# A change to a kernel

A Trainium2 kernel in raw Bass. Each change is traced through the code before it is run; then its result is given, and at the end why.

## The inputs

From the reference program:

~~~python
D_MODEL = 1024
BATCH = 1
SEQ = 256
DEPTH = 2
N_MIXERS = 2
N_REC_LAYERS = (DEPTH + 1) // 2
N_ATT_LAYERS = DEPTH // 2
EPS = 1e-6
D_RNN = D_MODEL
RG_BLOCKS = 4
RG_BW = D_RNN // RG_BLOCKS
CONV_W = 4
RG_C = 8.0
H_ATT = 16
D_QK = 64
D_V = 64
D_LAT = 128
H_IDX = 8
D_IDX = 64
TOPK_MAX = 256
Q_BLOCK = 128
ATT_SCALE = D_QK ** -0.5
IDX_W_SCALE = (H_IDX ** -0.5) * (D_IDX ** -0.5)
ATT_IN_SPLITS = [H_ATT * D_QK,
                 H_ATT * D_QK + D_LAT,
                 H_ATT * D_QK + D_LAT + H_IDX * D_IDX,
                 H_ATT * D_QK + D_LAT + H_IDX * D_IDX + D_IDX]
ATT_IN_DIM = ATT_IN_SPLITS[-1] + H_IDX
NUM_BUCKETS = 32
MAX_DISTANCE = 128
MAX_EXACT = NUM_BUCKETS // 2
D_FF = 4 * D_MODEL
DEPTH_2 = 1
GRID_W = 64
CTX_LEN = 256
D_BRANCH = D_MODEL // 2
NA_HEAD_DIM = 64
NA_HEADS = D_BRANCH // NA_HEAD_DIM
WIN_ROWS = 8
WIN_COLS = 16
Q_COLS = 16
BAND_COLS = min(Q_COLS + WIN_COLS, GRID_W)
SHORT_CONV_W = 3
CONF_CONV_W = 31
N_BRANCH = 3
NEG_INF = -1e30
def setup_inputs(seed=0):
    out = dict(first_inputs(seed))
    for name, value in second_inputs(seed + 1).items():
        if name != "x":
            out[name + "_2"] = value
    return out
def setup_inputs(seed=0):
    import zlib
    import numpy as np
    out = dict(_drawn_inputs(seed))
    spreads = {}
    factors = {'rec_b_a': 8.0,
     'rec_b_x': 8.0,
     'att_kv_norm_g': 7.488,
     'ctx_2': 2.742,
     'q_norm_g_2': 8.0,
     'k_norm_g_2': 8.0,
     'rpb_2': 52.912,
     'conv_conf_b_2': 8.0,
     'ln_conf_g_2': 5.851,
     'ln_conf_b_2': 25.811}
    for name, (base, spread) in spreads.items():
        noise = np.random.default_rng([zlib.crc32(name.encode()), seed]).standard_normal(out[name].shape)
        drawn = base * np.exp(spread * noise) if base else spread * noise
        out[name] = __import__('jax').numpy.asarray(drawn.astype(out[name].dtype))
    for name, factor in factors.items():
        out[name] = (out[name] * factor).astype(out[name].dtype)
    return out
~~~

## The kernel

This version passes the check below. Parts that the changes do not touch are left out, as marked.

~~~python
from contextlib import ExitStack
import numpy as np
import concourse.bass as bass
from concourse import mybir
F32 = mybir.dt.float32
F32R = mybir.dt.float32r
ACT = mybir.ActivationFunctionType
ALU = mybir.AluOpType
P = 128
S = 256
D = 1024
DT = D // P
# ... lines 13 to 15 left out
QB = S // P
# ... lines 17 to 20 left out
H_IDX, D_IDX = 8, 64
# ... lines 22 to 28 left out
BT = DB // P
# ... lines 30 to 38 left out
STAGES = [("xr", 2), ("gate", 4), ("up0", 16), ("down0", 16),
# ... lines 40 to 49 left out
NUNITS = dict(STAGES)
# ... lines 51 to 57 left out
NR = 4
# ... lines 59 to 61 left out
F0 = {}
_u = 0
for _n, _c in FILLS:
    F0[_n] = _u
# ... lines 66 to 86 left out
    def wait(self, n=None):
# ... lines 88 to 91 left out
def quads(eng, u0, u1, body):
    u = u0
    while u < u1 and (u % 4 or u < 4):
        body(u // 4, u % 4)
        u += 1
    full = (u1 - u) // 4
    if full >= 2:
        with eng.Fori(u // 4, u // 4 + full) as q:
            for r in range(4):
                body(q, r)
        u += 4 * full
    while u < u1:
        body(u // 4, u % 4)
        u += 1
def build(nc, w, plain_w, ada_w, x_in, ctx_in, cond_in, cols_in, wi_in, relb_in, rpb_in, c_ident, c_caus, c_oh, c_grp, c_grpT, c_col,
          rel_scratch, out):
    with ExitStack() as ctx:
        def sb(name, shape, dt=F32, scope=ctx):
            return scope.enter_context(nc.sbuf_tensor(name, shape, dt))
        def sem(name):
            return ctx.enter_context(nc.semaphore(name))
# ... lines 113 to 119 left out
        ones = sb("ones", [P, P])
# ... lines 121 to 123 left out
        R = sb("R", [P, 2, S])
        rctx = sb("rctx", [P, S])
        sqt = sb("sqt", [P, 2, S])
# ... lines 127 to 139 left out
        hch = sb("hch", [P, DT, S], F32R)
        hcl = sb("hcl", [P, DT, S], F32R)
# ... lines 142 to 185 left out
        cx = sb("cx", [P, DT, S])
# ... lines 187 to 194 left out
        with ExitStack() as room:
            ci = sb("ci", [P, 6, S], F32, room)
            qT = sb("qT", [P, DT, S], F32, room)
            kT = sb("kT", [P, DT, S], F32, room)
            V = sb("V", [P, QB, D], F32, room)
# ... lines 200 to 217 left out
            den = sb("den", [P, 2, 4], F32, room)
            rden = sb("rden", [P, 2, 4], F32, room)
        bank = [ctx.enter_context(nc.psum_tensor(f"bank{i}", [P, 512], F32)) for i in range(8)]
        LOGIT = (bank[4], bank[5])
# ... lines 222 to 234 stand in the diff
            conf_root conf_normed conf_act short_conv yb_ready ya_ready yc_ready ys_hi ys_lo merged_ready
            merged_hi merged_lo out_ready out_stored borders_ready borders5_ready""".split()
        S_ = {n: sem(n) for n in names}
# ... lines 238 to 246 left out
        def two(b):
            return b[:, :].rearrange("p (a n) -> p a n", a=2)
        def x5(t):
            return (bb if t < BT else bc)[:, t % BT]
        block = ctx.enter_context(nc.Block())
# ... lines 252 to 257 stand in the diff
        def _(sp):
            def load_x(j):
                sp.dma_start(x[:, 2 * j:2 * j + 2], x_in[:, 2 * j:2 * j + 2]).then_inc(s_x[j], 16)
            def load_plain(n):
# ... lines 262 to 297 left out
        def _(pool):
            ch = Chain(pool, S_["pool_chain"])
            G = nc.gpsimd
            G.memset(ones[:], 1.0).then_inc(S_["ones_ready"], 1)
            G.memset(eps[:], EPS).then_inc(S_["ones_ready"], 1)
            G.memset(eps2[:], EPS * EPS).then_inc(S_["ones_ready"], 1)
            G.memset(xr[:, :, 0:CONV_W - 1], 0.0).then_inc(S_["borders_ready"], 1)
# ... lines 305 to 311 left out
            def load_ada_beside(q, r, u0):
                if isinstance(q, int):
                    n = q * 4 + r - u0
                    load_ada({0: 6, 1: 7, 14: 14, 15: 15}[n])
                elif r % 2:
                    q0, a = u0 // 4 + 1, r // 2
                    pool.wait_ge(S_["ada_used"], q * 2 + (8 + a - 2 * q0 - 1))
# ... lines 319 to 325 stand in the diff
                ins = G.tensor_tensor(dst, dst, t, ALU.add)
                if last:
                    ins.then_inc(S_["squares_summed"], 1)
                else:
                    ch.link(ins)
            def squares_by_pair(src, k, ready, after=None):
                zero_acc(k)
                for j in range(4):
                    ready(j)
                    add_squares(src[:, 2 * j:2 * j + 2], sqt[:], acc[:], j == 3)
                    if after:
                        after(j)
            def squares_by_tile(k, f0, before=None, after=None):
                zero_acc(k)
                for m in range(DT):
                    if before:
                        before(m)
                    pool.wait_ge(S_["bank_emptied"], f0 + m + 1)
                    add_squares(x[:, m], sqt[:, 0], acc[:, m % 2], m == DT - 1)
                    if after:
                        after(m)
            squares_by_pair(x, 0, lambda j: pool.wait_ge(s_x[j], 16))
# ... lines 348 to 354 left out
            for h in range(2):
                for n in (2 * h, 2 * h + 1):
                    t2 = slice(2 * n, 2 * n + 2)
                    pool.wait_ge(S_["rg_bank_read"], 8 * h + 4 + 2 * (n % 2) + 2)
                    G.tensor_tensor(iu[:, t2], iu[:, t2], xc[:, t2], ALU.mult).then_inc(S_["ixc_ready"], 1)
                for n in (2 * h, 2 * h + 1):
                    t2 = slice(2 * n, 2 * n + 2)
                    pool.wait_ge(S_["decay_ready"], 2 * n + 2)
                    G.tensor_tensor(a2[:, t2], ra[:, t2], ra[:, t2], ALU.mult).then_inc(S_["a2_ready"], 1)
            squares_by_pair(x, 1, lambda j: pool.wait_ge(S_["bank_emptied"], F0["rec_out"] + j + 1),
                            after=lambda j: load_ada(2 + j))
            def mlp_squares(name):
                u0, f0 = U0["up" + name], F0["up" + name]
                def square(q, r):
                    pool.wait_ge(S_["bank_emptied"], q * 4 + (r + 1 - u0 + f0))
                    G.tensor_tensor(sqb[:, r % 2], tq[:, r % 2], tq[:, r % 2], ALU.mult).then_inc(S_["h_square"], 1)
                    if name == "0":
                        load_ada_beside(q, r, u0)
                quads(pool, u0, u0 + NUNITS["up" + name], square)
            pool.wait_ge(S_["chunk_used"], 2 * U0["up0"])
            pool.dma_start(cx[:], ctx_in).then_inc(S_["ctx_loaded"], 16)
            mlp_squares("0")
            def load_ada_down(m):
                for i in ADA_DOWN[m]:
                    if i + 2 < ADA_M:
                        load_ada(i + 2)
            def load_rel_bias(m):
                p0 = m * RCOPY
                pool.dma_start(relB[p0:p0 + RCOPY], bass.AP(tensor=rel_scratch.tensor, offset=P - 1 - p0,
# ... lines 384 to 397 stand in the diff
            squares_by_pair(x, 4, lambda j: pool.wait_ge(S_["bank_emptied"], F0["att_out"] + j + 1))
            mlp_squares("1")
            def scale_ctx(m):
                if m == 0:
                    pool.wait_ge(S_["rstd_ready"], 3)
                G.tensor_tensor(cx[:, m], cx[:, m], rctx[:], ALU.mult).then_inc(S_["ctx_scaled"], 1)
            squares_by_tile(5, F0["down1"], scale_ctx)
# ... lines 405 to 417 left out
            def mask_bias(h):
                pool.wait_ge(s_bl[h % 2], 64 * (h // 2 + 1))
                G.tensor_tensor(bl[:, h % 2, :, 0:S], bl[:, h % 2, :, 0:S], wide(colm[:]), ALU.add)\
                    .then_inc(S_["bias2_ready"], 1)
            G.memset(bl[:, :, :, S:2 * S], 0.0).then_inc(S_["borders5_ready"], 1)
            load_bias(0)
            load_bias(1)
            G.memset(cvp[:, :, 0:1], 0.0).then_inc(S_["borders5_ready"], 1)
            G.memset(cvp[:, :, S + 1:S + 2], 0.0).then_inc(S_["borders5_ready"], 1)
            G.memset(up[:, :, 0:CC_W // 2], 0.0).then_inc(S_["borders5_ready"], 1)
            G.memset(up[:, :, S + CC_W // 2:], 0.0).then_inc(S_["borders5_ready"], 1)
            for i, (src, name) in enumerate(((kk[:, :, S:2 * S], "ck"), (kk[:, :, 0:S], "k"), (q2[:], "q2"))):
                pool.wait_ge(S_["bank_emptied"], F0[name] + 2)
                G.tensor_tensor(qsq[i][:], src, src, ALU.mult).then_inc(S_["qk_squared"], 1)
# ... lines 432 to 440 left out
            G.tensor_tensor(bb[:], bb[:], bc[:], ALU.mult).then_inc(S_["yb_ready"], 1)
            pool.wait_ge(S_["outs2_copied"], NG2 // 2)
            G.tensor_tensor(oT[:], oT[:], za[:], ALU.mult).then_inc(S_["ya_ready"], 1)
            pool.wait_ge(S_["conf_centred"], 1)
            G.tensor_tensor(ca[:], cu[:], cu[:], ALU.mult).then_inc(S_["conf_squared"], 1)
        @block.tensor
        def _(pe):
            mmul = nc.tensor.matmul
            def acc3(dst, slot, off, rh, rlo, start, stop):
# ... lines 450 to 452 left out
                return mmul(dst, lo, rh, start=False, stop=stop)
            def chunk_ready(q, r, c):
                pe.wait_ge(S_["w_lo_ready"], q * 8 + 2 * r + c + 1)
            def emptied(n, s="bank_emptied"):
                if not (isinstance(n, int) and n < 2):
                    pe.wait_ge(S_[s], n - 1)
            def gemm(u0, n, f0, rhs, parity=None, banks=(0, 1), s="bank_emptied", first_wait=None, free=None):
                def unit(q, r):
                    par = (r - u0 + f0) % 2
                    b = bank[banks[par]]
                    if free is not None:
                        free(q * 4 + r - u0)
                    else:
                        emptied(q * 4 + (r - u0 + f0), s)
                    for c in range(2):
                        chunk_ready(q, r, c)
                        for k in range(DT):
                            if first_wait is not None and c == 0 and isinstance(q, int) and q * 4 + r == u0:
                                first_wait(k)
                            mm = acc3(b[:, c * S:(c + 1) * S], (2 * r + c) % 4, k * P, *rhs(k), k == 0, k == DT - 1)
                        mm.then_inc(S_["chunk_used"], 1)
                quads(pe, u0, u0 + n, unit)
            def stage(name, rhs, skip=0, n=None, **kw):
                n = NUNITS[name] - skip if n is None else n
                gemm(U0[name] + skip, n, F0[name] + skip, rhs, **kw)
            def xs(k):
# ... lines 479 to 486 stand in the diff
                mmul(TURN[:, 0:S], ones[:], acc[:, 1], start=False, stop=True).then_inc(S_["sum_in_psum"], 1)
            def plain_gemm(name, unit, f, rhs, first_wait=None):
                b = bank[f % 2]
                if f >= 2:
                    pe.wait_ge(S_["bank_emptied"], f - 1)
                for c in range(2):
                    n = N0[name] + 2 * unit + c
                    pe.wait_ge(s_plain[n % NR], 16 * (n // NR + 1))
                    for k in range(DT):
                        if first_wait is not None and c == 0:
                            first_wait(k)
                        mm = mmul(b[:, c * S:(c + 1) * S], plain[:, n % NR, k * P:(k + 1) * P], rhs(k),
                                  start=k == 0, stop=k == DT - 1)
                    mm.then_inc(S_["plain_used"], 1)
            def block_gates(h):
                for i in range(2):
                    n = N0[f"w_ax{h}"] + i
                    pe.wait_ge(s_plain[n % NR], 16 * (n // NR + 1))
                    for e in range(2):
# ... lines 506 to 510 left out
                        for m in range(2):
                            for k in range(2):
                                w0 = (e * 4 + m * 2 + k) * P
                                mm = mmul(bank[2 + b][:, m * S:(m + 1) * S], plain[:, n % NR, w0:w0 + P],
                                          xc[:, 2 * blk + k], start=k == 0, stop=k == 1)
                    mm.then_inc(S_["plain_used"], 1)
# ... lines 517 to 521 left out
            mmul(bank[4][0:H1, 0:RLEN], relb[:], reloh[:], start=True, stop=True).then_inc(S_["rel_psum"], 1)
# ... lines 523 to 532 left out
            def mlp(name, i, ks):
                base = (8, 24)[i]
                stage("up" + name, xs, n=1, first_wait=lambda k: pe.wait_ge(S_["x_lo_ready"], base + k + 1))
                square_sum(ks)
                stage("up" + name, xs, skip=1)
                u0, f0 = U0["down" + name], F0["down" + name]
                def unit(q, r):
                    half = (r - u0) % 2
                    par = ((r - u0) // 2 + f0) % 2
                    b = bank[par]
                    if half == 0:
                        pe.wait_ge(S_["bank_emptied"], q * 2 + ((r - u0) // 2 + f0 - 1))
                    for c in range(2):
                        chunk_ready(q, r, c)
                        for k in range(8):
                            kt = 16 * half + 8 * c + k
                            if isinstance(q, int) and q * 4 + r - u0 < 2:
                                pe.wait_ge(S_["h_lo"], 16 * i + kt // 2 + 1)
# ... lines 551 to 559 stand in the diff
            stage("lat", xs, n=1, first_wait=lambda k: pe.wait_ge(S_["x_lo_ready"], 16 + k + 1))
            square_sum(3)
            stage("lat", xs, skip=1)
            pe.wait_ge(S_["wi_lo"], 1)
            for k in range(DT):
                mmul(OUTB[0:2 * H_IDX, 0:S], wihl[:, k], xh[:, k], start=k == 0, stop=False)
                mm = mmul(OUTB[0:2 * H_IDX, 0:S], wihl[:, k], xl[:, k], start=False, stop=k == DT - 1)
            mm.then_inc(S_["wi_psum"], 1)
            pe.wait_ge(S_["c_square"], 1)
            pe.wait_ge(S_["root_ready"], 4)
            mmul(TURN[:, 0:S], ones[:], csq[:], start=True, stop=True).then_inc(S_["c_sum"], 1)
            def dots(g):
# ... lines 572 to 575 left out
                for i in range(2):
                    mm = mmul(LOGIT[g % 2][:, i * nk:(i + 1) * nk], ci[lo:lo + 64, 1 + 2 * j + i, b * P:(b + 1) * P],
                              ci[lo:lo + 64, 5, 0:nk], start=True, stop=True)
                mm.then_inc(S_["dots_full"], 1)
            pe.wait_ge(S_["bank_emptied"], F0["lat"] + 3)
            for j in range(4):
                dots(2 * j)
                if j == 0:
                    pe.wait_ge(S_["wi_rows"], 1)
                    pe.wait_ge(S_["consts_loaded"], 16)
                    for b in range(QB):
                        for i in range(2):
                            mm = mmul(OUTB[:, S + b * H_IDX:S + (b + 1) * H_IDX], wit[:, b * P:(b + 1) * P],
                                      ident[0:2 * H_IDX, i * H_IDX:(i + 1) * H_IDX], start=i == 0, stop=i == 1)
                    mm.then_inc(S_["wi_cols"], 1)
                dots(2 * j + 1)
# ... lines 592 to 602 stand in the diff
            sl = (2 * u + 1) % 4
# ... lines 604 to 610 stand in the diff
                    mmul(dst, cnl[:, tok], wh, start=False, stop=False)
                    mm = mmul(dst, cnh[:, tok], wl, start=False, stop=True)
                    if 2 * b + hf < 3:
                        mm.then_inc(S_["v_full"], 1)
            mm.then_inc(S_["chunk_used"], 1)
            def logits(g):
                b, t0, nt, nk = GROUPS[g]
# ... lines 618 to 620 left out
                am = amask[:, b * P:b * P + nk].unsqueeze(1).to_broadcast([P, nt, nk])
                for e in range(2):
                    mmul(PAIR[g % 2][e][:, 0:nt * nk].rearrange("p (i k) -> p i k", i=nt), identr[:], am,
                         start=True, stop=False)
                for i in range(nt):
                    for e in range(2):
                        lo = 64 * e
                        mm = mmul(PAIR[g % 2][e][:, i * nk:(i + 1) * nk], qT[lo:lo + 64, t0 + i, b * P:(b + 1) * P],
                                  kT[lo:lo + 64, t0 + i, 0:nk], start=False, stop=i == nt - 1)
                mm.then_inc(S_["logits_full"], 1)
            def turn(src, depth, ready, copied, done, g):
                pe.wait_ge(S_[ready], g + 1)
                if g:
                    pe.wait_ge(S_[copied], g)
                for i in range(4):
                    mm = nc.tensor.transpose(TURN[:, i * P:(i + 1) * P], src[:, g % depth, i * P:(i + 1) * P], ident[:])
                mm.then_inc(S_[done], 1)
# ... lines 638 to 650 stand in the diff
            pe.wait_ge(S_["kv_emptied"], 4)
            pe.wait_ge(S_["c_root"], 1)
            for g in range(NG + 3):
                if g == 1:
                    pe.wait_ge(S_["kv_emptied"], 8)
                if g < NG:
                    logits(g)
                if 2 <= g < NG + 2:
                    turn(pt, 3, "probs_ready", "turned_copied", "probs_turned", g - 2)
                if g >= 3:
                    outs(g - 3)
            pe.wait_ge(S_["outs_lo"], NG)
# ... lines 663 to 666 left out
            mmul(OUTB[:, 0:S], ones[:], h5_acc, start=True, stop=True).then_inc(S_["h5_sum"], 1)
            square_sum(5)
            stage("ck", hcs, skip=1)
            def values(name, rh, rlo, unit):
                u, f0 = U0[name] + unit, F0[name]
                if unit == 0:
                    pe.wait_ge(S_["bank_emptied"], f0)
                for c in range(2):
                    chunk_ready(0, 0, 2 * u + c)
                    sl = (2 * u + c) % 4
                    for i in range(2):
                        k = 4 * unit + 2 * c + i
                        wh, wl = whi[:, sl, i * 512:(i + 1) * 512], wlo[:, sl, i * 512:(i + 1) * 512]
                        for b in range(QB):
                            tok = slice(b * P, (b + 1) * P)
# ... lines 682 to 684 left out
                            mm = mmul(dst, rlo[:, k, tok], wh, start=False, stop=k == DT - 1)
                    mm.then_inc(S_["chunk_used"], 1)
# ... lines 687 to 693 left out
            for j in range(12):
                if j % 4 == 0:
                    pe.wait_ge(S_["qk_squared"], j // 4 + 1)
                mm = mmul(OUTB[0:24, 0:S], grp[:, j], qsq[j // 4][:, j % 4], start=j == 0, stop=j == 11)
            mm.then_inc(S_["qk_sums"], 1)
            stage("ca", xs, n=1)
            pe.wait_ge(S_["qk_rstd"], 1)
            for i in range(6):
                if i >= 2:
                    pe.wait_ge(S_["qk_normed"], i - 1)
                for e in range(2):
                    dst = bank[2 + i % 2][:, e * S:(e + 1) * S]
                    mm = mmul(dst, grpT[:, 2 * i + e], rqi, start=True, stop=True)
                mm.then_inc(S_["qk_spread"], 1)
# ... lines 708 to 717 left out
            def outs2(p):
# ... lines 719 to 722 left out
                for kb in range(4):
                    for e in range(2):
                        mm = mmul(OUTB[64 * e:64 * e + 64, 0:P], vv[:, kb, t * P + 64 * e:t * P + 64 * e + 64],
                                  pT2[:, e, kb * P:(kb + 1) * P], start=kb == 0, stop=kb == 3)
                mm.then_inc(S_["outs2_full"], 1)
# ... lines 728 to 749 left out
            for t in range(BT):
                mm = mmul(TURN[:, 0:S], ones[:], cu[:, t], start=t == 0, stop=t == BT - 1)
# ... lines 752 to 755 left out
            for t in range(BT):
                mm = mmul(OUTB[:, 0:S], ones[:], ca[:, t], start=t == 0, stop=t == BT - 1)
            mm.then_inc(S_["conf_var"], 1)
            gemm(U0["gates"] + 7, 5, G0["gates"] + 7, xs, banks=(2, 3), s="act_bank_emptied")
            for i, name in enumerate(("out_a", "out_b", "out_c")):
                pe.wait_ge(S_["ys_lo"], i + 1)
                for j in range(4):
                    emptied(F0[name] + j)
                    C = 2 * U0[name] + j
                    chunk_ready(0, 0, C)
                    for m in range(2):
                        for k in range(BT):
                            mm = acc3(bank[(F0[name] + j) % 2][:, m * S:(m + 1) * S], C % 4, (m * BT + k) * P,
                                      xh[:, YS[i] + k], xl[:, YS[i] + k], k == 0, k == BT - 1)
                    mm.then_inc(S_["chunk_used"], 1)
            def free_out(j):
                if j < 2:
                    pe.wait_ge(S_["bank_emptied"], F0["w_o2"] + j - 1)
# ... lines 774 to 779 left out
        def _(act):
            A = nc.scalar.activation
            ch = Chain(act, S_["act_chain"])
            def split_chunk(q, c):
# ... lines 784 to 787 left out
                A(whi[:, sl], raw[:, sl], ACT.Copy).then_inc(S_["w_hi_ready"], 1)
# ... lines 789 to 798 left out
            def x_hi(t, g):
                A(xh[:, t], x[:, t], ACT.Copy, scale=col(g, t)).then_inc(S_["x_hi_ready"], 1)
            def root(k):
                act.wait_ge(S_["sum_in_psum"], k + 1)
                if k:
                    act.wait_ge(S_["rstd_ready"], k)
                A(rt[:], TURN[:, 0:S], ACT.Sqrt, bias=eps[:], scale=1.0 / D).then_inc(S_["root_ready"], 1)
# ... lines 806 to 809 left out
            for t in range(DT):
                act.wait_ge(s_x[t // 2], 16)
                A(gate[:, t], x[:, t], ACT.Copy, scale=col("g_mix0", t)).then_inc(S_["xg_ready"], 1)
# ... lines 813 to 817 left out
            A(lamt[:, 2], lamt[:, 1], ACT.Ln, bias=ones[:, 0:1]).then_inc(S_["lam_parts"], 1)
            A(lamt[:, 3], col("lam", 0, 8), ACT.Relu, scale=-1.0).then_inc(S_["lam_parts"], 1)
            root(0)
            split(0, 1)
            def gelu(j):
                act.wait_ge(S_["bank_emptied"], F0["gate"] + j + 1)
                A(gate[:, 2 * j:2 * j + 2], gate[:, 2 * j:2 * j + 2], ACT.Gelu_apprx_tanh).then_inc(S_["gate_ready"], 1)
# ... lines 825 to 836 left out
            def decays(h):
                ch.wait()
                for t in range(4 * h, 4 * h + 4):
                    A(ra[:, t], ra[:, t], ACT.Exp, scale=lamt[:, 5, t:t + 1]).then_inc(S_["decay_ready"], 1)
            def rg_root(n):
                act.wait_ge(S_["one_minus_a2"], n + 1)
                A(a2[:, 2 * n:2 * n + 2], tv[:, 2 * n:2 * n + 2], ACT.Sqrt).then_inc(S_["rg_scale"], 1)
            act.wait_ge(S_["cond_loaded"], 16)
            A(cond[:], cond[:], ACT.Silu).then_inc(S_["cond_ready"], 1)
# ... lines 846 to 860 left out
            gelu(2)
            split(1, 2)
            gelu(3)
            for j in range(4):
# ... lines 865 to 870 stand in the diff
                    first = isinstance(q, int) and q * 4 + r == u0
                    for c in range(2 if first else 3, 5):
                        split_chunk(q, 2 * r + c)
                    if first:
                        root(k)
                    act.wait_ge(S_["bank_emptied"], q * 4 + (r + 1 - u0 + f0))
                    act.wait_ge(S_["ones_ready"], 3)
                    A(hhi[:, bass.ds(q * 8 + 2 * (r - u0), 2)], tq[:, r % 2], ACT.Square).then_inc(S_["h_hi"], 1)
# ... lines 879 to 885 stand in the diff
                    act.wait_ge(S_["bank_emptied"], F0["down" + name] + m + 1)
                    if g_next:
                        x_hi(m, g_next)
                    if name == "1":
                        act.wait_ge(S_["ctx_modulated"], m + 1)
                        A(hch[:, m], cx[:, m], ACT.Copy).then_inc(S_["ctx_hi"], 1)
            mlp("0", 1, "g_mix1", 0)
            act.wait_ge(S_["wi_loaded"], 16)
            A(wihl[:, :, 0:H_IDX], wiw[:], ACT.Copy).then_inc(S_["wi_hi"], 1)
# ... lines 895 to 897 left out
            A(identr[:], ident[:], ACT.Copy).then_inc(S_["identr_ready"], 1)
# ... lines 899 to 901 left out
            A(crt[:], TURN[:, 0:S], ACT.Sqrt, bias=eps[:], scale=1.0 / LAT).then_inc(S_["c_root"], 1)
            for g in range(8):
# ... lines 904 to 909 left out
                A(rl[:, g % 2, 0:2 * n], LOGIT[g % 2][:, 0:2 * n], ACT.Relu).then_inc(S_["dots_relu"], 1)
                if g == 1:
                    act.wait_ge(S_["c_normed"], 1)
                    A(cnh[:], cn[:], ACT.Copy).then_inc(S_["c_hi"], 1)
            ahead(U0["ukuv"])
            for j in range(4):
                if j < 3:
# ... lines 917 to 929 stand in the diff
                for i in range(2 * nt):
                    if g >= 3 and i == 0:
                        act.wait_ge(S_["probs_turned"], g - 2)
                    if g >= 2 and i == 0:
                        act.wait_ge(S_["probs_ready"], g - 1)
                    sl = slice(i * nk, (i + 1) * nk)
                    ins = A(pt[:, g % 3, sl], lt[:, g % 2, sl], ACT.Exp, scale=-1.0, bias=nm[:, g % 2, i:i + 1],
                            accum_out=den[:, g % 2, i:i + 1])
                ins.then_inc(S_["exp_ready"], 1)
            def copy_turned(g):
                act.wait_ge(S_["probs_turned"], g + 1)
                if g >= 2:
                    act.wait_ge(S_["outs_full"], g - 1)
                A(pT[:, g % 2], TURN[:, :], ACT.Copy).then_inc(S_["turned_copied"], 1)
            for g in range(NG + 3):
                if g < NG:
                    softmax(g)
                if 2 <= g < NG + 2:
                    copy_turned(g - 2)
# ... lines 949 to 956 stand in the diff
                x_hi(2 * j, "g_mlp1")
                x_hi(2 * j + 1, "g_mlp1")
            mlp("1", 4, None, 0)
            ahead(U0["ck"])
            act.wait_ge(S_["h5_sum"], 1)
            A(h5_rt, OUTB[:, 0:S], ACT.Sqrt, bias=eps2[:], scale=1.0 / D).then_inc(S_["h5_root"], 1)
            root(5)
            def h5_hi(t):
                act.wait_ge(S_["h5_ready"], t + 1)
                A(xh[:, t], x5(t), ACT.Copy).then_inc(S_["h5_hi"], 1)
# ... lines 967 to 979 left out
            A(rq, OUTB[0:24, 0:S], ACT.Sqrt, bias=eps[0:24], scale=1.0 / 64).then_inc(S_["qk_root"], 1)
# ... lines 981 to 989 left out
            def copy_turned2(g):
# ... lines 991 to 993 left out
                A(pT2[:, g % 2], TURN[:, :], ACT.Copy).then_inc(S_["turned2_copied"], 1)
            def copy_out2(p):
                t, b = p // 2, p % 2
                act.wait_ge(S_["outs2_full"], p + 1)
                A(oT[:, t, b * P:(b + 1) * P], OUTB[:, 0:P], ACT.Copy).then_inc(S_["outs2_copied"], 1)
# ... lines 999 to 1007 left out
            def empty(name, i, dst, fn):
                act.wait_ge(S_["chunk_used"], 2 * (U0[name] + i) + 2)
                A(dst[:, 2 * i:2 * i + 2], two(bank[2 + (G0[name] + i) % 2]), fn).then_inc(S_["act_bank_emptied"], 1)
# ... lines 1011 to 1027 left out
            def ys_hi(i):
                act.wait_ge(S_[("ya_ready", "yb_ready", "yc_ready")[i]], 1)
                A(xh[:, YS[i]:YS[i] + 4], (oT, bb, cu)[i][:], ACT.Copy).then_inc(S_["ys_hi"], 1)
            for i in range(5, 12):
# ... lines 1032 to 1035 left out
                if i == 7:
                    act.wait_ge(S_["conf_var"], 1)
                    act.wait_ge(S_["rstd_ready"], 6)
                    A(rt[:], OUTB[:, 0:S], ACT.Sqrt, bias=eps[:], scale=1.0 / DB).then_inc(S_["conf_root"], 1)
# ... lines 1040 to 1058 left out
        def _(dve):
# ... lines 1060 to 1141 left out
            def empty_xr(j):
# ... lines 1143 to 1149 left out
                dve.wait_ge(S_["bank_emptied"], j + 1)
# ... lines 1151 to 1156 left out
            V_.tensor_copy(relt[:], bank[4][0:H1, 0:RLEN]).then_inc(S_["rel_table"], 1)
# ... lines 1158 to 1218 left out
            def mlp(name, i, k, g_next, base):
                u0, f0 = U0["up" + name], F0["up" + name]
                def h_lo(q, r):
                    dve.wait_ge(S_["h_square"], q * 4 + (r - u0 + 16 * i))
                    dve.wait_ge(S_["h_hi"], q * 4 + (r - u0 + 16 * i))
                    d = bass.ds(q * 8 + 2 * (r - 1 - u0), 2)
                    V_.tensor_tensor(hlo[:, d], sqb[:, (r - 1) % 2], hhi[:, d].bitcast(F32), ALU.subtract)\
                        .then_inc(S_["h_lo"], 1)
                def unit(q, r):
                    first = isinstance(q, int) and q * 4 + r == u0
                    for c in range(2 if first else 3, 5):
                        split_chunk(q, 2 * r + c)
                    if first:
                        rstd(k, R[:, 1])
                    dve.wait_ge(S_["chunk_used"], q * 8 + (2 * r + 2))
                    emptied(V_.scalar_tensor_tensor(tq[:, r % 2], two(bank[(r - u0 + f0) % 2]), 0.0, wide(R[:, 1]),
# ... lines 1235 to 1237 left out
                    if name == "0":
                        ada_beside(q, r, u0)
                quads(dve, u0, u0 + NUNITS["up" + name], unit)
# ... lines 1241 to 1247 stand in the diff
                    if m and g_next:
                        x_lo(m - 1, g_next, base + m)
                    if name == "0":
                        ada_tile(ADA_DOWN[m][0])
                    if name == "1":
                        dve.wait_ge(S_["ctx_scaled"], m + 1)
                        V_.tensor_scalar(cx[:, m], cx[:, m], gs[:, m, 1:2], ada[:, m, 1:2], ALU.mult, ALU.add)\
# ... lines 1255 to 1263 left out
                    emptied(V_.tensor_tensor(x[:, m], bank[(F0["down" + name] + m) % 2][:, 0:S], x[:, m], ALU.add))
                    if name == "1":
                        dve.wait_ge(S_["bank_emptied"], F0["down1"] + m + 1)
# ... lines 1267 to 1312 left out
            def topk(b, i0, i1):
# ... lines 1314 to 1319 left out
                if i1 == TOPK // 8:
                    ch.link(V_.tensor_scalar(am, dst, 0.5 * TAKEN, MASKED, ALU.is_gt, ALU.mult))
                    V_.tensor_tensor(am, am.bitcast(F32), cs, ALU.add).then_inc(S_["mask_ready"], 1)
            dve.wait_ge(S_["caus_loaded"], 16)
            for j in range(4):
# ... lines 1325 to 1335 left out
                emptied(V_.scalar_tensor_tensor(qT[:, 2 * j:2 * j + 2], two(bank[(F0["q"] + j) % 2]), ATT_SCALE,
                                                wide(R[:, 0]), ALU.mult, ALU.mult))
            ahead(U0["ukuv"])
            topk(1, 0, 4)
            def read_logits(g):
                b, t0, nt, nk = GROUPS[g]
                dve.wait_ge(S_["logits_full"], g + 1)
                if g >= 2:
                    dve.wait_ge(S_["exp_ready"], g - 1)
                if g == 0:
                    dve.wait_ge(S_["rel_bias_loaded"], 16 * (P // RCOPY))
                for i in range(2 * nt):
                    sl = slice(i * nk, (i + 1) * nk)
                    ps = PAIR[g % 2][i % 2][:, (i // 2) * nk:(i // 2 + 1) * nk]
                    ins = V_.tensor_tensor_reduce(lt[:, g % 2, sl], ps, relB[:, 2 * t0 + i, S - nk:S], -1.0, 3e38, ALU.add,
                                                  ALU.min, nm[:, g % 2, i:i + 1])
                ins.then_inc(S_["logits_read"], 1)
            def norm_probs(g):
                b, t0, nt, nk = GROUPS[g]
                dve.wait_ge(S_["exp_ready"], g + 1)
                ch.link(V_.reciprocal(rden[:, g % 2, 0:2 * nt], den[:, g % 2, 0:2 * nt]))
                for i in range(2 * nt):
                    sl = slice(i * nk, (i + 1) * nk)
                    ins = V_.tensor_scalar(pt[:, g % 3, sl], pt[:, g % 3, sl], rden[:, g % 2, i:i + 1], None, ALU.mult)
                ins.then_inc(S_["probs_ready"], 1)
            def outs_lo(g):
# ... lines 1362 to 1368 stand in the diff
                if g < NG:
                    read_logits(g)
                if g >= 4:
                    outs_lo(g - 4)
# ... lines 1373 to 1381 left out
            def ctx_lo(m):
                dve.wait_ge(S_["ctx_hi"], m + 1)
                V_.tensor_tensor(hcl[:, m], cx[:, m], hch[:, m].bitcast(F32), ALU.subtract).then_inc(S_["ctx_lo"], 1)
            def norm_squares(m):
                dst = h5_sq if m else h5_acc
                ins = V_.scalar_tensor_tensor(dst, x[:, m], gf2[:, m:m + 1], x[:, m], ALU.mult, ALU.mult)
                if m:
                    ch.link(ins)
                    dve.wait_ge(S_["h5_squares"], m)
                    ins = V_.tensor_tensor(h5_acc, h5_acc, h5_sq, ALU.add)
# ... lines 1392 to 1400 left out
            def h5(t):
# ... lines 1402 to 1404 left out
                V_.tensor_scalar(x5(t), x5(t), ada[:, t, 0:1], None, ALU.add).then_inc(S_["h5_ready"], 1)
# ... lines 1406 to 1615 left out
    return np.eye(P, dtype=np.float32), caus, oh, grp, np.ascontiguousarray(grp.transpose(2, 1, 0)), colm
# ... lines 1617 to 1692 left out
~~~

## The check

Each version is built for the chip and then run in the instruction-level simulator with its race detector on. The run must end, and the outputs must be finite and agree with the reference within bounds. A version can fail by a data race, a semaphore race, a deadlock, NaN or inf, wrong values, a read of memory that it has not written, or a refusal by the build. The simulator fills memory that was never written with NaN and refuses most reads of bytes that still belong to an earlier tile.

## Change 1, to the kernel above

~~~diff
--- before.py
+++ after.py
@@ -222,13 +222,14 @@
         PAIR = ((bank[4], bank[5]), (bank[2], bank[3]))
         TURN = bank[6]
         OUTB = bank[7]
+        OUTS = (bank[7], bank[1])
         names = """xg_ready plain_used cols_loaded consts_loaded rel_loaded w_hi_ready w_lo_ready chunk_used bank_emptied
             act_bank_emptied ada_used ada_summed cond_loaded cond_ready ones_ready x_hi_ready x_lo_ready
             squares_summed sum_in_psum root_ready rstd_ready dve_chain act_chain pool_chain rel_psum rel_table
             rel_stored rel_bias_loaded mask_ready bias2_ready k_full v_full kv_emptied gate_ready conv_ready rg_bank_read lam_parts lam_ready
             decay_ready a2_ready ixc_ready one_minus_a2 rg_scale y_ready h_hi h_square h_lo wi_loaded caus_loaded wi_hi wi_lo
             wi_psum wi_rows wi_cols identr_ready c_square c_sum c_root c_normed c_hi c_lo dots_full dots_relu dots_used logits_full logits_read
-            exp_ready probs_ready probs_turned turned_copied outs_full outs_hi outs_lo ctx_loaded ctx_scaled
+            exp_ready probs_ready probs_turned turned_copied outs_full outs_hi outs_lo ctx_loaded ctx_squared ctx_added ctx_scaled
             ctx_modulated ctx_hi ctx_lo h5_squares h5_sum h5_root h5_ready h5_hi h5_lo consts5_loaded qk_squared qk_sums
             qk_root qk_rstd qk_spread qk_normed logits2_full logits2_read exp2_ready probs2_ready probs2_turned
             turned2_copied outs2_full outs2_copied conf_conv conf_sum conf_centred conf_squared conf_var
@@ -252,6 +253,7 @@
         GROUPS = [(0, 2 * i, 2, P) for i in range(4)] + [(1, i, 1, S) for i in range(8)]
         NG = len(GROUPS)
         NG2 = 2 * H2
+        KV_BANK = (2, 3, 0, 1)
         YS = (8, 0, 4)
         L2_UNIT = U0["cg"] - 1
         @block.sync
@@ -319,7 +321,7 @@
                     pool.dma_start(ada_raw[:, a], ada_w[q * 2 + (8 + a - 2 * q0)]).then_inc(s_adaw[a], 16)
             def zero_acc(k):
                 if k:
-                    pool.wait_ge(S_["sum_in_psum"], k)
+                    pool.wait_ge(S_["sum_in_psum"], 2 if k == 3 else k)
                 ch.link(G.memset(acc[:], 0.0))
             def add_squares(src, t, dst, last):
                 ch.link(G.tensor_tensor(t, src, src, ALU.mult))
@@ -384,14 +386,19 @@
                                                             ap=[[H1 * RLEN - 1, RCOPY], [RLEN, H1], [1, S]]))\
                     .then_inc(S_["rel_bias_loaded"], 16)
             def beside_down(m):
-                if m >= 2:
-                    load_ada_down(m)
+                load_ada_down(m)
                 load_rel_bias(m)
+            def add_ctx_squares(m):
+                if m < 4:
+                    pool.wait_ge(S_["ctx_squared"], 2 * m + 2)
+                    if m:
+                        ins = G.tensor_tensor(R[:, 0], R[:, 0], rctx[:], ALU.add).then_inc(S_["ctx_added"], 1)
+                        pool.wait_ge(S_["ctx_added"], 2 * m)
+                    ins = G.tensor_tensor(R[:, 0], R[:, 0], sqt[:, 1], ALU.add)
+                    ins.then_inc(S_["ctx_added"], 1)
             pool.dma_start(wiw[:], wi_in).then_inc(S_["wi_loaded"], 16)
-            squares_by_pair(cx, 2, lambda j: pool.wait_ge(S_["ctx_loaded"], 16),
-                            after=lambda j: load_ada_down(j // 2) if j % 2 else None)
             pool.wait_ge(S_["rel_stored"], 16)
-            squares_by_tile(3, F0["down0"], after=beside_down)
+            squares_by_tile(3, F0["down0"], add_ctx_squares, beside_down)
             pool.dma_start(caus[:], c_caus).then_inc(S_["caus_loaded"], 16)
             pool.wait_ge(S_["bank_emptied"], F0["lat"] + 1)
             G.tensor_tensor(csq[:], ci[:, 0], ci[:, 0], ALU.mult).then_inc(S_["c_square"], 1)
@@ -479,8 +486,12 @@
                 return xh[:, k], xl[:, k]
             def hcs(k):
                 return hch[:, k], hcl[:, k]
+            def ctx_square_sum():
+                pe.wait_ge(S_["ctx_added"], 7)
+                pe.wait_ge(S_["root_ready"], 2)
+                mmul(TURN[:, 0:S], ones[:], R[:, 0], start=True, stop=True).then_inc(S_["sum_in_psum"], 1)
             def square_sum(k):
-                pe.wait_ge(S_["squares_summed"], k + 1)
+                pe.wait_ge(S_["squares_summed"], k + 1 if k < 2 else k)
                 if k:
                     pe.wait_ge(S_["root_ready"], k)
                 mmul(TURN[:, 0:S], ones[:], acc[:, 0], start=True, stop=False)
@@ -551,9 +562,9 @@
                             mm = acc3(b[:, 0:S], (2 * r + c) % 4, k * P, hhi[:, kt], hlo[:, kt], kt == 0, kt == FT - 1)
                         mm.then_inc(S_["chunk_used"], 1)
                 if name == "0":
-                    quads(pe, u0, u0 + 6, unit)
-                    square_sum(2)
-                    quads(pe, u0 + 6, u0 + NUNITS["down0"], unit)
+                    quads(pe, u0, u0 + 8, unit)
+                    ctx_square_sum()
+                    quads(pe, u0 + 8, u0 + NUNITS["down0"], unit)
                 else:
                     quads(pe, u0, u0 + NUNITS["down1"], unit)
             mlp("0", 0, 1)
@@ -592,11 +603,13 @@
                 stage("q", xs, skip=j, n=1)
             u = U0["ukuv"]
             pe.wait_ge(S_["c_lo"], 1)
-            pe.wait_ge(S_["bank_emptied"], F0["q"] + 4)
             chunk_ready(0, 0, 2 * u)
-            for j in range(DT):
+            for n in range(DT):
+                if n == 4:
+                    pe.wait_ge(S_["bank_emptied"], F0["q"] + 4)
+                j = 2 * KV_BANK[n // 2] + n % 2
                 mm = acc3(bank[j // 2][:, (j % 2) * S:(j % 2 + 1) * S], (2 * u) % 4, j * P, cnh[:], cnl[:], True, True)
-                if j in (1, 3, 5):
+                if n in (1, 3, 5):
                     mm.then_inc(S_["k_full"], 1)
             mm.then_inc(S_["chunk_used"], 1)
             chunk_ready(0, 0, 2 * u + 1)
@@ -604,7 +617,7 @@
             for b in range(QB):
                 for hf in range(2):
                     pe.wait_ge(S_["kv_emptied"], 2 * b + hf + 1)
-                    dst = bank[2 * b + hf][:, :]
+                    dst = bank[KV_BANK[2 * b + hf]][:, :]
                     tok = slice(b * P, (b + 1) * P)
                     wh, wl = whi[:, sl, hf * 512:(hf + 1) * 512], wlo[:, sl, hf * 512:(hf + 1) * 512]
                     mmul(dst, cnh[:, tok], wh, start=True, stop=False)
@@ -638,13 +651,13 @@
             def outs(g):
                 b, t0, nt, nk = GROUPS[g]
                 pe.wait_ge(S_["turned_copied"], g + 1)
-                if g:
-                    pe.wait_ge(S_["outs_lo"], g)
+                if g >= 2:
+                    pe.wait_ge(S_["outs_lo"], g - 1)
                 for i in range(nt):
                     for kb in range(nk // P):
                         for e in range(2):
                             j, f0 = (2 * i + e) * (nk // P) + kb, (t0 + i) * P + 64 * e
-                            mm = mmul(OUTB[64 * e:64 * e + 64, i * P:(i + 1) * P], V[:, kb, f0:f0 + 64],
+                            mm = mmul(OUTS[g % 2][64 * e:64 * e + 64, i * P:(i + 1) * P], V[:, kb, f0:f0 + 64],
                                       pT[:, g % 2, j * P:(j + 1) * P], start=kb == 0, stop=kb == nk // P - 1)
                 mm.then_inc(S_["outs_full"], 1)
             pe.wait_ge(S_["identr_ready"], 1)
@@ -865,6 +878,13 @@
                 act.wait_ge(S_["bank_emptied"], F0["rec_out"] + j + 1)
                 x_hi(2 * j, "g_mlp0")
                 x_hi(2 * j + 1, "g_mlp0")
+            def square_ctx(m):
+                if m == 0:
+                    act.wait_ge(S_["ctx_loaded"], 16)
+                else:
+                    act.wait_ge(S_["ctx_added"], 2 * m - 1)
+                A(rctx[:] if m else R[:, 0], cx[:, 2 * m], ACT.Square).then_inc(S_["ctx_squared"], 1)
+                A(sqt[:, 1], cx[:, 2 * m + 1], ACT.Square).then_inc(S_["ctx_squared"], 1)
             def mlp(name, k, g_next, base):
                 u0, f0 = U0["up" + name], F0["up" + name]
                 def unit(q, r):
@@ -879,7 +899,9 @@
                 quads(act, u0, u0 + NUNITS["up" + name], unit)
                 for m in range(DT):
                     u = U0["down" + name] + 2 * m
-                    if name == "0" and m == 3:
+                    if name == "0" and m < 4:
+                        square_ctx(m)
+                    if name == "0" and m == 4:
                         root(2)
                     for c in range(3, 7 if m < DT - 1 else 6):
                         split_chunk(0, 2 * u + c)
@@ -917,13 +939,14 @@
                     act.wait_ge(S_["k_full"], j + 1)
                 else:
                     act.wait_ge(S_["chunk_used"], 2 * U0["ukuv"] + 1)
-                A(kT[:, 2 * j:2 * j + 2], two(bank[j]), ACT.Copy).then_inc(S_["kv_emptied"], 1)
+                c = KV_BANK[j]
+                A(kT[:, 2 * c:2 * c + 2], two(bank[c]), ACT.Copy).then_inc(S_["kv_emptied"], 1)
             for j in range(4):
                 if j < 3:
                     act.wait_ge(S_["v_full"], j + 1)
                 else:
                     act.wait_ge(S_["chunk_used"], 2 * U0["ukuv"] + 2)
-                A(V[:, j // 2, (j % 2) * 512:(j % 2 + 1) * 512], bank[j][:, :], ACT.Copy).then_inc(S_["kv_emptied"], 1)
+                A(V[:, j // 2, (j % 2) * 512:(j % 2 + 1) * 512], bank[KV_BANK[j]][:, :], ACT.Copy).then_inc(S_["kv_emptied"], 1)
             def softmax(g):
                 b, t0, nt, nk = GROUPS[g]
                 act.wait_ge(S_["logits_read"], g + 1)
@@ -949,8 +972,8 @@
                 if g >= 3:
                     act.wait_ge(S_["outs_full"], g - 2)
                     b, t0, nt, nk = GROUPS[g - 3]
-                    A(hch[:, t0:t0 + nt, b * P:(b + 1) * P], OUTB[:, 0:nt * P].rearrange("p (a n) -> p a n", n=P),
-                      ACT.Copy).then_inc(S_["outs_hi"], 1)
+                    o = OUTS[(g - 3) % 2][:, 0:nt * P]
+                    A(hch[:, t0:t0 + nt, b * P:(b + 1) * P], o.rearrange("p (a n) -> p a n", n=P), ACT.Copy).then_inc(S_["outs_hi"], 1)
             for j in range(4):
                 ahead(U0["att_out"] + j)
                 act.wait_ge(S_["bank_emptied"], F0["att_out"] + j + 1)
@@ -1241,7 +1264,7 @@
                 h_lo((u0 + 16) // 4, (u0 + 16) % 4)
                 for m in range(DT):
                     u = U0["down" + name] + 2 * m
-                    if name == "0" and m == 3:
+                    if name == "0" and m == 4:
                         rstd(2, rctx[:])
                     split_chunk(0, 2 * u + 3)
                     split_chunk(0, 2 * u + 4)
@@ -1362,7 +1385,8 @@
                 b, t0, nt, nk = GROUPS[g]
                 dve.wait_ge(S_["outs_hi"], g + 1)
                 t, tok = slice(t0, t0 + nt), slice(b * P, (b + 1) * P)
-                ins = V_.tensor_tensor(hcl[:, t, tok], OUTB[:, 0:nt * P].rearrange("p (a n) -> p a n", n=P),
+                o = OUTS[g % 2][:, 0:nt * P]
+                ins = V_.tensor_tensor(hcl[:, t, tok], o.rearrange("p (a n) -> p a n", n=P),
                                        hch[:, t, tok].bitcast(F32), ALU.subtract)
                 ins.then_inc(S_["outs_lo"], 1)
             for g in range(NG + 4):
~~~

### Trace

1. Hunks, in order.
- OUTS = (bank[7], bank[1]); new semaphores ctx_squared, ctx_added; KV_BANK = (2, 3, 0, 1).
- zero_acc(3) waits sum_in_psum 2 instead of 3.
- Pool: load_ada_down for every m; add_ctx_squares sums into R[:,0] from rctx and sqt[:,1]; squares_by_pair(cx, 2) removed.
- PE: ctx_square_sum on TURN; square_sum waits k for k ≥ 2; down0 is split at unit 8 instead of 6.
- PE: K and V bank order; the q+4 wait moved before n = 4.
- PE, ACT, DVE: outs on banks 7 and 1, with the outs_lo wait one group later.
- ACT: square_ctx(m) for m < 4, and root(2) at m = 4; DVE rstd(2) at m = 4.

2. Does the two-way handshake count right? ACT m=0 writes R[:,0] and sqt[:,1], so ctx_squared is 2. Pool m=0 waits 2, adds sqt[:,1], and ctx_added is 1. ACT m=1 waits 2*1-1 = 1, writes rctx and sqt[:,1], and ctx_squared is 4. Pool m=1 waits 4, adds rctx (ctx_added 2), waits 2, adds sqt[:,1] (3). ACT m=2 waits 3. Pool m=3 ends at 7, which is what `pe.wait_ge(S_["ctx_added"], 7)` asks. Tiles 0 to 7 of cx are each added once.

3. Is Pool's read of R[:,0] after its own earlier write ordered? The Trainium skill's GPSIMD page says program order is no barrier between the Q7 cores. The two adds of one m are split by `pool.wait_ge(S_["ctx_added"], 2 * m)`. Across m, Pool waits ctx_squared 2m+2; ACT reaches that only after ctx_added 2m-1, the completion of the previous add. Ordered both ways.

4. ACT overwrites sqt[:,1], rctx and R[:,0]; who used them before? sqt was Pool's scratch for squares 1. Its chained adds end in squares_summed 2, then sum_in_psum 2, which root(1) on ACT awaited in up0. During squares_by_tile Pool writes only `sqt[:, 0]`. rctx has no earlier use in the printed lines. R[:,0] served the first mixer on DVE; ACT in up0 has waited for bank_emptied of later DVE work. Later, `rstd(2, rctx[:])` follows root(2), which follows sum_in_psum 3 and so ctx_added 7. The next reuse of R[:,0] as a statistic (the q scaling reads R[:,0]) lies behind the same sum. No conflict appears here.

5. Removed ctx_loaded wait on Pool: cx is now read by ACT after `act.wait_ge(S_["ctx_loaded"], 16)`. Pool next touches cx in scale_ctx, which waits rstd_ready 3, behind the squares. That covers the removed wait.

6. squares_summed and acc: the increments are now squares 0, 1, 3, 4, 5, giving 1 to 5. square_sum(3) waits 3, (4) waits 4, (5) waits 5. zero_acc(3) may clear acc once sum_in_psum is 2, since the ctx sum no longer reads acc. zero_acc(4) and (5) still wait 4 and 5, and ctx_square_sum supplies the third increment. TURN: the ctx matmul waits root_ready 2, square_sum(3) waits 3.

7. Can down0 lock up? PE runs units 0 to 7 (m = 0..3) and then waits ctx_added 7. That needs ACT square_ctx(3) at the top of ACT's m=3, after bank_emptied of m=2, and Pool's before(3), after the same. Unit chunks: in iteration m ACT splits 2u+3 to 2u+6, so m=3 supplies the last chunk of unit 7 before root(2) at m=4. DVE m=3 needs only those matmuls. Then PE, ACT root(2) and DVE rstd(2) follow in turn at m=4. ACT square_ctx(m) needs Pool's before(m-1), which needs DVE only up to m-2. No cycle.

8. The ada loads for m = 0 and 1 now come after `pool.wait_ge(S_["bank_emptied"], f0 + m + 1)`. In up0, n = 14 and 15 load tiles 14 and 15, so the two slots are full for the start of down0. DVE m=0 uses ADA_DOWN[0], and tile i+2 is loaded after it. A cycle would need three tiles within one m. ADA_DOWN is left out; for m ≥ 2 this order is already in use. On printed lines no cycle is shown.

9. K: n=0,1 write bank 2, n=2,3 bank 3, before the q+4 wait. Could bank 2 or 3 still be busy? q lives in banks 0 and 1 (`bank[(F0["q"] + j) % 2]`), dots in 4 and 5, wi in 7. The printed earlier users of banks 2 and 3 are the recurrent gates, read under rg_bank_read long before; Pool and DVE work depending on those reads is already waited for on PE. Banks 0 and 1 come at n = 4, after the wait. Weight slice j*P goes with bank j//2, and ACT copies `kT[:, 2 * c:2 * c + 2]` from bank c. For n=5, KV_BANK[2] = 0 and j = 1: k_full 3, ACT j=2 copies bank 0. The last copy waits chunk_used. Values land right.

10. V: block i = 2b+hf waits kv_emptied i+1, the copy out of KV_BANK[i]; V[:, j//2] reads KV_BANK[j]. Logits g=0 uses banks 4 and 5 with qT complete (q+4 was awaited) and kT complete at kv_emptied 4. g=1 uses banks 2 and 3 after kv_emptied 8.

11. outs: group g writes OUTS[g%2]. g=2 needs bank 7 free: `pe.wait_ge(S_["outs_lo"], g - 1)` = 1, meaning group 0's DVE read is done, itself after ACT's outs_hi. g=11 waits 10, covering group 9. g=1 writes bank 1 at loop step 4, after kv_emptied 8, and bank 1 is the last V copy. pT reuse still waits outs_full g-1. Are accumulation bits disturbed? The Trainium skill's PSUM page says a first_mm clears its bank and quadrants; the e halves lie in different quadrants, and i=1 starts after i=0 ended (nk//P = 1 when nt = 2). For nt = 1 only one group per quadrant is open.

12. Bank 1 after the loop: PE waits outs_lo NG before the output projection, so both engines have left it. ACT and DVE index OUTS by (g-3)%2 and g%2 of the same group, so they meet PE's bank.

13. Legality: Pool adds touch only SBUF; ACT Square with SBUF operands is ordinary; the fp32 matmul of ones with R[:,0] has the shape of the former one. No SBUF is added.

14. Weighing: no fault followed from a printed line. The riskiest new access is ACT and Pool sharing R[:,0], rctx and sqt[:,1], closed by `act.wait_ge(S_["ctx_added"], 2 * m - 1)`. What remains open is the unseen ADA_DOWN and left-out readers of R[:,0]. The forecast is that the check is passed.

Verdict before the run: it passes the check (chance of passing: 84 in 100).

### Result

The version passed the check. It also gave the right result on a Trainium2 chip.

## Why change 1 passed

A near version failed with a data race:

~~~text
PsumBankConflict: PSUM bank conflict (core 0): PE WRITE(bank7) and the earlier Activation READ(bank7) both use PSUM bank 7, partitions 0-31, and nothing orders them: the earlier instruction is Activation instruction #240 and engine PE is only synchronized with Activation instructions through #239.
Prior Instruction I-7400 : ACT Activation wait:S[outs_full]>=1 out=[dt.float32r@hch_set:[[2048, 128], [256, 2], [1, 128]]] in=[dt.float32@bank7_set:[[512, 128], [1, 256]], 0, 1, 0] func=ActivationFunctionType.Copy  update:S[outs_hi]++1
[cut]
~~~

From that version to this one:

~~~diff
--- before.py
+++ after.py
@@ -223,4 +223,5 @@
         TURN = bank[6]
         OUTB = bank[7]
+        OUTS = (bank[7], bank[1])
         names = """xg_ready plain_used cols_loaded consts_loaded rel_loaded w_hi_ready w_lo_ready chunk_used bank_emptied
             act_bank_emptied ada_used ada_summed cond_loaded cond_ready ones_ready x_hi_ready x_lo_ready
@@ -653,10 +654,9 @@
                 if g >= 2:
                     pe.wait_ge(S_["outs_lo"], g - 1)
-                o0 = S * (g % 2)
                 for i in range(nt):
                     for kb in range(nk // P):
                         for e in range(2):
                             j, f0 = (2 * i + e) * (nk // P) + kb, (t0 + i) * P + 64 * e
-                            mm = mmul(OUTB[64 * e:64 * e + 64, o0 + i * P:o0 + (i + 1) * P], V[:, kb, f0:f0 + 64],
+                            mm = mmul(OUTS[g % 2][64 * e:64 * e + 64, i * P:(i + 1) * P], V[:, kb, f0:f0 + 64],
                                       pT[:, g % 2, j * P:(j + 1) * P], start=kb == 0, stop=kb == nk // P - 1)
                 mm.then_inc(S_["outs_full"], 1)
@@ -973,5 +973,5 @@
                     act.wait_ge(S_["outs_full"], g - 2)
                     b, t0, nt, nk = GROUPS[g - 3]
-                    o = OUTB[:, S * ((g - 3) % 2):S * ((g - 3) % 2) + nt * P]
+                    o = OUTS[(g - 3) % 2][:, 0:nt * P]
                     A(hch[:, t0:t0 + nt, b * P:(b + 1) * P], o.rearrange("p (a n) -> p a n", n=P), ACT.Copy).then_inc(S_["outs_hi"], 1)
             for j in range(4):
@@ -1386,5 +1386,5 @@
                 dve.wait_ge(S_["outs_hi"], g + 1)
                 t, tok = slice(t0, t0 + nt), slice(b * P, (b + 1) * P)
-                o = OUTB[:, S * (g % 2):S * (g % 2) + nt * P]
+                o = OUTS[g % 2][:, 0:nt * P]
                 ins = V_.tensor_tensor(hcl[:, t, tok], o.rearrange("p (a n) -> p a n", n=P),
                                        hch[:, t, tok].bitcast(F32), ALU.subtract)
~~~

It could most easily have broken at group 1's output matmuls. `if g >= 2: pe.wait_ge(S_["outs_lo"], g - 1)` lets PE begin group g before ACT and DVE have read group g-1. `OUTS = (bank[7], bank[1])` makes that safe: group 1 writes bank 1 while group 0 is read from bank 7. Group 2 returns to bank 7 only after `outs_lo` 1, which follows `outs_hi` 1, so both readers are done.

The near version kept the same wait but split OUTB into column halves with `o0 = S * (g % 2)`. Its message shows ACT #240, waiting `outs_full` >= 1, reading 256 columns of bank 7, and a PE write to bank 7 that is ordered only through ACT #239. The writer is likely group 1: its one ACT wait, `turned_copied` 2, is met by `copy_turned(1)`, which stands just ahead of that read.

The deciding rule is in both the Trainium skill's PSUM page and the message: engines are kept apart by bank and quadrant, so disjoint columns do not help.

Bank 1 is free because its last V copy is the eighth `kv_emptied`, which PE awaits at `if g == 1`, and `outs(1)` comes at g = 4.

The trace in hindsight. The forecast was right. Step 11 decided it: group 1 writes bank 1, group 2 waits `outs_lo` 1, and group 11 waits 10, which covers group 9; these recount correctly. Step 14 instead ranked the sharing of R[:,0], rctx and sqt[:,1] as riskiest. That handshake holds too: `ctx_added` runs 1, 3, 5, 7 at the ends of m = 0 to 3.

Step 8 rested on the left-out ADA_DOWN and the body of `load_ada`, and steps 4 and 9 partly on left-out readers of R[:,0] and of banks 2 and 3. The pass, with the race detector on, settles those doubts for the simulator. The chip run adds a right result for this version. The near version's collision on a chip is not run.

To carry over. When a wait on an output buffer is relaxed by one group so that PE can run ahead of its readers, check that consecutive groups lie in different PSUM banks, not merely in different columns of one bank, and that the second bank's earlier readers are awaited.
